# Hybrid transformer layer combining windowed attention, gated convolution and modulated merge projections

A Trainium2 kernel in Tile, and a series of changes to it. Each change is traced through the code, then its result is given.

The kernel runs the input projection in two halves of 1024 prompt tokens, the first half also carrying the 8 sample tokens; each quad of `quads[p]` forms two output tiles on the TensorEngine through a Strassen-type scheme over split fp32r operands. Python generators in four lanes (`rows_lane`, `at_lane`, `mix_lane`, `smp_lane`) trace row stores, attention, convolution norm, the combination of heads and the sample work between the products. The `clock` numbers decide when the lanes and `conv_lane` take their next steps; names in `done`, `zdone` and `tiles_done` decide what may be traced, and `flush()` issues the stores deferred by `later`. Intermediate tensors go through DRAM tiles such as `sg_d`, `zq_d` and `og_d`, and tracked accesses to tiles produce the waits between engines and DMAs. A last phase reads `og_d`, `cg_d`, `tm_d` and `tn_d`, applies the output projections and stores `y_prompt` and `y_sample`.

## The inputs

The reference program's inputs, by name, type and shape:

~~~text
x_prompt: float32 [1, 2048, 1024]
x_sample: float32 [8, 1, 1024]
c_prompt: float32 [1, 1024]
c_sample: float32 [8, 1024]
cache_kv_w128: float32 [8, 128, 2, 4, 128]
cache_kv_w512: float32 [8, 512, 2, 4, 128]
cache_kv_w2048: float32 [8, 1024, 2, 4, 128]
state_conv: float32 [8, 30, 512]
w_c: float32 [1024, 3072]
b_c: float32 [3072]
w_in: float32 [1024, 8704]
b_in: float32 [8704]
conv_w: float32 [31, 512]
conv_b: float32 [512]
conv_norm_g: float32 [512]
conv_norm_b: float32 [512]
w_pa: float32 [512, 1024]
w_pb: float32 [512, 1024]
w_o: float32 [1024, 1024]
ln_g: float32 [1024]
ln_b: float32 [1024]
~~~

## The kernel

This version passes the check below. Parts that the changes do not touch are left out, as marked.

~~~python
import math
from contextlib import ExitStack
import concourse.bass as bass
import concourse.tile as tile
from concourse import mybir
from concourse._compat import with_exitstack
F32 = mybir.dt.float32
F32R = mybir.dt.float32r
AF = mybir.ActivationFunctionType
OP = mybir.AluOpType
AX = mybir.AxisListType
PSUM = bass.MemoryType.PSUM
DRAM = bass.MemoryType.DRAM
P = 128
D = 1024
L = 2048
NB = 8
T = L + NB
KT = D // P
GROUPS = ((128, 1), (512, 4), (2048, 16))
NKEY = (128, 128, 64)
ALPHA = 2.0 ** 0.25
EPS = 1e-5
QSC = 128.0 ** -0.5
BIG = 1e30
C_Q, C_K, C_V, C_GA, C_UA, C_UG, C_GB, C_MA, C_MB = 0, 12, 24, 36, 40, 44, 48, 52, 60
K_ID, K_TB, K_SB, K_OH, K_END = 0, 128, 384, 707, 771
OPS = ("a11", "a12", "s2", "s1", "s3", "s4", "a22")
SUB = 258
def slope(g, j):
    return 2.0 ** (-8.0 * (4 * g + j + 1) / 12.0)
def f32(ap):
    return ap.bitcast(F32)
@with_exitstack
def hybrid_layer(ctx: ExitStack, tc: tile.TileContext, I, O):
    nc = tc.nc
    ctx.enter_context(tc.manual_schedule())
    PE, ACT, DVE, POOL = nc.tensor, nc.scalar, nc.vector, nc.gpsimd
    def ld(out, in_):
        nc.sync.dma_start(out, in_)
    clock = {"pe": 0.0, "dve": 0.0}
    def cost(ap, per=1.17, fix=60):
        n = 1
        for s in ap.shape[1:]:
            n *= s
        clock["dve"] += (fix + per * n) / 1000.0
    def vts(out, a, s1, s2, op0, op1=None):
        cost(out, 0.8)
        if op1 is None:
            DVE.tensor_scalar(out, a, s1, None, op0=op0)
        else:
            DVE.tensor_scalar(out, a, s1, s2, op0=op0, op1=op1)
    def vtt(out, a, b, op):
        cost(out)
        DVE.tensor_tensor(out, a, b, op=op)
    def vstt(out, a, s, b, op0, op1):
        cost(out)
        DVE.scalar_tensor_tensor(out, a, s, b, op0=op0, op1=op1)
    def vred(out, a, op, negate=False):
        cost(a)
        DVE.tensor_reduce(out, a, axis=AX.X, op=op, negate=negate)
    def vcopy(out, a):
        cost(out, 1.0)
        DVE.tensor_copy(out, a)
    post = []
    def later(fn):
        post.append(fn)
    def flush():
        fns, post[:] = post[:], []
        for fn in fns:
            fn()
    def opened(name, **kw):
        cm = tc.tile_pool(name=name, reuse_waits="tile", **kw)
        return cm, cm.__enter__()
    def closed(cm):
        cm.__exit__(None, None, None)
    cst = ctx.enter_context(tc.tile_pool(name="cst", bufs=1))
    dp = ctx.enter_context(tc.tile_pool(name="dp", bufs=1, space=DRAM))
    rw_cm, rw = opened("rw", bufs=1)
    wp_cm, wp = opened("wp", bufs=1)
    hp_cm, hp = opened("hp", bufs=1)
    psA_cm = tc.tile_pool(name="psA", bufs=1, space=PSUM)
    psA = psA_cm.__enter__()
    def ps(tag, shape=(P, 512)):
        return psA.tile(list(shape), F32, name="ps_" + tag, tag=tag, bufs={"S": 3}.get(tag, 1))
    ident = cst.tile([P, P], F32, name="ident")
    ld(ident, I["consts"][:, K_ID:K_ID + P])
    mhalf = cst.tile([P, 1], F32, name="mhalf")
    DVE.memset(mhalf, -0.5)
    orow = [dp.tile([L, 3, 130], F32, name=f"orow{j}") for j in range(4)]
    zq_d = {(n, h): dp.tile([P, L], F32, name=f"z{n}{h}") for n in "qk" for h in range(12)}
    vr_d = [dp.tile([L, P], F32, name=f"vr{h}") for h in range(12)]
    sg_d = [dp.tile([P, L], F32, name=f"sg{j}") for j in range(4)]
    sb_d = dp.tile([4, P, L], F32, name="sb_d")
    ysp_d = dp.tile([4, P, L], F32, name="ysp_d")
    og_d = dp.tile([4, P, T], F32, name="og_d")
    cg_d = dp.tile([4, P, T], F32, name="cg_d")
    tm_d = dp.tile([8, P, T], F32, name="tm_d")
    tn_d = dp.tile([8, P, T], F32, name="tn_d")
    smp_d = dp.tile([3, 3, 32, P], F32, name="smp_d")
    gate_d = dp.tile([9, D], F32, name="gate_d")
    cT = cst.tile([P, KT, 9], F32, name="cT")
    modT = cst.tile([P, 2, KT, 9], F32, name="modT")
    shT, s1T = modT[:, 0], modT[:, 1]
    bT = cst.tile([P, 92], F32, name="bT")
    hbT = cst.tile([P, 68], F32, name="hbT")
    cwT = cst.tile([P, 4, 34], F32, name="cwT")
    cgb = cst.tile([P, 4, 2], F32, name="cgb")
    cgb4 = cst.tile([P, 4, 2], F32, name="cgb4")
    sqkv = {n: cst.tile([P, 3, 32], F32, name="s" + n) for n in "qkv"}
    sga = cst.tile([P, 4, NB], F32, name="sga")
    sgb = cst.tile([P, 4, NB], F32, name="sgb")
    sua = cst.tile([P, 4, NB], F32, name="sua")
    sug = cst.tile([P, 4, NB], F32, name="sug")
    us = cst.tile([P, 4, NB], F32, name="us")
    sm_ = cst.tile([P, 16, NB], F32, name="smg")
    ysS = cst.tile([P, 4, NB], F32, name="ysS")
    oT = cst.tile([P, 4, NB], F32, name="oT")
    utail = cst.tile([P, 4, 30], F32, name="utail")
    A = {}
    def new_op(n):
        A[n] = hp.tile([P, 2, 4, 2 * SUB], F32R, name="A" + n, tag="A" + n)
    for n in OPS:
        new_op(n)
    def tiles_of():
        heads = [(g, j) for j in range(4) for g in range(2)] + [(2, j) for j in range(4)]
        t = [(kind,) + h for h in heads for kind in "vkq"]
        z = [(t[2 * n], t[2 * n + 1]) for n in range(18)]
        U = [(("ua", i, 0), ("ug", i, 0)) for i in range(4)]
        GB = [(("gb", i, 0), ("gb", i + 1, 0)) for i in (0, 2)]
        GA = [(("ga", i, 0), ("ga", i + 1, 0)) for i in (0, 2)]
        M = [(("ma", i, 0), ("mb", i, 0)) for i in range(8)]
        front = [x for i in range(4) for x in [U[i]] + z[3 * i:3 * i + 3]]
        return [front + z[12:] + GB + GA + M, front + GB + GA + z[12:] + M]
    quads = tiles_of()
    stream = [(p, n) for p in range(2) for n in range(len(quads[p]))]
    def col_of(t):
        kind, a, b = t
        if kind in "qkv":
            return {"q": C_Q, "k": C_K, "v": C_V}[kind] + 4 * a + b
        return {"ga": C_GA, "ua": C_UA, "ug": C_UG, "gb": C_GB, "ma": C_MA, "mb": C_MB}[kind] + a
    raws = {}
    def w_load(s, e):
        if s >= len(stream):
            return
        p, n = stream[s]
        for x in range(2):
            col = col_of(quads[p][n][x])
            r = raws[s, e, x] = rw.tile([P, 4, P], F32, name="raw", tag="raw", bufs=8)
            ld(r, I["w_in"][:, col * P:(col + 1) * P].rearrange("(k e p) n -> p e k n", e=2, p=P)[:, e])
    bops = {}
    split_no = [0]
    on_dve = [2]
    def w_make(s, n):
        def split(r):
            t = bops[s, n] = bp.tile([P, 2, 4, P], F32R, name="bop", tag="bop", bufs=nbop[0])
            ACT.activation(t[:, 0], r, AF.Copy)
            split_no[0] += on_dve[0]
            eng = POOL
            if split_no[0] >= 7:
                split_no[0] -= 7
                eng = DVE
                cost(r)
            eng.tensor_tensor(t[:, 1], r, f32(t[:, 0]), op=OP.subtract)
        def sub(out, a, b):
            vtt(out, a, b, OP.subtract)
        R = lambda e, x: raws[s, e, x]
        if n == "b11":
            split(R(0, 0))
        elif n == "b21":
            split(R(1, 0))
            sub(R(0, 0), R(0, 1), R(0, 0))
        elif n == "T2":
            t2 = rw.tile([P, 4, P], F32, name="t2", tag="t2")
            sub(t2, R(1, 1), R(0, 0))
            split(t2)
            sub(R(1, 0), R(1, 0), t2)
        elif n == "T1":
            split(R(0, 0))
            sub(R(0, 1), R(1, 1), R(0, 1))
        elif n == "T3":
            split(R(0, 1))
        elif n == "b22":
            split(R(1, 1))
        else:
            split(R(1, 0))
            for k in [k for k in raws if k[0] == s]:
                raws.pop(k)
    nbop = [6]
    st_cm, st = opened("st", bufs=1, side="right")
    ctok = st.tile([9, D], F32, name="ctok", tag="ctok")
    nc.scalar.dma_start(ctok[0:1, :], I["c_prompt"])
    nc.scalar.dma_start(ctok[1:9, :], I["c_sample"])
    wcs, xs = {}, {}
    def wc_load(b, h, k):
        wcs[b, h, k] = st.tile([P, 4, 256], F32, name="wc", tag="wc", bufs=6)
        ld(wcs[b, h, k], I["w_c"][k * 512:(k + 1) * 512, h * D + b * 256:h * D + (b + 1) * 256].rearrange("(k p) n -> p k n", p=P))
    def x_load(b):
        xs[b] = st.tile([P, 8, 256], F32, name="xs", tag="xs", bufs=2)
        ld(xs[b], I["x_prompt"][0, 0:1024, b * 256:(b + 1) * 256].rearrange("(t p) n -> p t n", p=P))
    HK = ((0, 0), (0, 1), (1, 0), (1, 1))
    for h, k in HK:
# ... lines 203 to 206 left out
    bnat = st.tile([92, P], F32, name="bnat")
    nc.scalar.dma_start(bnat[0:68, :], I["b_in"].rearrange("(n p) -> n p", p=P))
    nc.scalar.dma_start(bnat[68:92, :], I["b_c"].rearrange("(n p) -> n p", p=P))
    cwn = st.tile([34, 512], F32, name="cwn", tag="cwn")
# ... lines 211 to 217 left out
    xsm = st.tile([9, D], F32, name="xsm", tag="ctok")[:NB]
    nc.scalar.dma_start(xsm, I["x_sample"].rearrange("b s d -> b (s d)"))
    mbias = st.tile([P, 2, KT], F32, name="mbias")
# ... lines 221 to 244 left out
    def mod_finish(b, pmod):
        mrow = st.tile([34, 512], F32, name="mrow", tag="cwn")[0:9]
        DVE.tensor_copy(mrow, pmod)
        pt = ps("S", (P, 2, 2, 18))
        for x in range(4):
            PE.transpose(pt[:, x // 2, x % 2, 0:9], mrow[:, x * P:(x + 1) * P], ident[:9, :9])
        m = modT[:, :, 2 * b:2 * b + 2, :]
        DVE.tensor_tensor(m, pt[:, :, :, 0:9], mbias[:, :, 2 * b:2 * b + 2][:, :, :, None].to_broadcast([P, 2, 2, 9]), op=OP.add)
    def subs_view(t):
        return t.rearrange("p (s n) -> p s n", n=SUB)
# ... lines 255 to 266 left out
    def prep_mod(b, pxs, pq):
        F = {}
        hs = st.tile([P, 2, NB], F32, name="hs", tag="hs", bufs=2)
        DVE.tensor_tensor(hs, pq, s1T[:, 2 * b:2 * b + 2, 1:9], op=OP.mult)
        DVE.tensor_tensor(hs, hs, shT[:, 2 * b:2 * b + 2, 1:9], op=OP.add)
        for t in range(2):
            for e in range(2):
                kt = 2 * b + e
                f = F[t, e] = st.tile([P, 2 * SUB], F32, name=f"f{t}{e}", tag=f"f{t}{e}")
# ... lines 276 to 283 left out
        for n in ("s1", "s2", "s3", "s4"):
            f[n] = st.tile([P, 2 * SUB], F32, name="f" + n, tag="f" + n)
# ... lines 286 to 306 left out
    class Lane:
        def __init__(self):
            self.work, self.ready = [], 0.0
        def add(self, gen):
            self.work.append(gen)
        def step(self):
            while self.work:
                try:
                    self.ready = clock["pe"] + (next(self.work[0]) or 0.0)
                    return True
                except StopIteration:
                    self.work.pop(0)
            return False
    rows_lane, at_lane, mix_lane, smp_lane = lanes = [Lane() for _ in range(4)]
    conv_lane, done = [], set()
    def mark(gen, *names):
        yield from gen
        done.update(names)
    def run_lanes():
        flush()
        live = [ln for ln in lanes if ln.work]
        if not live:
            return False
        ln = min(live, key=lambda x: x.ready)
        clock["pe"] = max(clock["pe"], ln.ready)
        ln.step()
        return True
    def guard(name):
        while name not in done:
            assert run_lanes() or name in done, name
    def conv_step():
        while conv_lane:
            try:
                next(conv_lane[0])
                return True
            except StopIteration:
                conv_lane.pop(0)
        return False
    def tick():
        flush()
        for ln in lanes:
            if ln.work and clock["pe"] >= ln.ready:
                ln.step()
        clock["dve"] = max(clock["dve"], clock["pe"] - 6)
        while clock["dve"] < clock["pe"] - 1:
            if not conv_step():
                break
    state = {"p": 0}
# ... lines 355 to 367 left out
    MAKE = ({10: (1, "b11"), 11: (1, "b21"), 13: (1, "T2"), 1: (0, "T1"), 2: (0, "T3"), 5: (0, "b22"), 7: (0, "T4")},
            {5: (1, "b11"), 6: (1, "b21"), 0: (-1, "b22"), 1: (0, "T2"), 2: (-1, "T4"), 3: (0, "T1"), 4: (0, "T3")})
    made = set()
    def make(s, n):
        if 0 <= s < len(stream) and (s, n) not in made:
            made.add((s, n))
            w_make(s, n)
    pv = {}
    def after(s, k):
        p = stream[s][0]
        m = MAKE[p].get(k)
        if m and (p == 1 or stream[min(s + m[0], len(stream) - 1)][0] == 0):
            make(s + m[0], m[1])
        if k in (0, 4) and stream[min(s + 1, len(stream) - 1)][0] >= 0:
# ... lines 382 to 385 left out
    def prev_p3(halves=False):
        product("s4", pv["s"], "b22", pv["W"], False, pv["off"], pv["n"], halves)
        pv["evs"][1](pv["W"][:, :pv["n"]], pv["u2"], pv["c"], pv["sub"])
    def prev_p4(halves=False):
        product("a22", pv["s"], "T4", pv["X"], False, pv["off"], pv["n"], halves)
        pv["evs"][0](pv["X"][:, :pv["n"]], None, pv["c"] + 1, pv["sub"])
        fn = pv["done"]
        pv.clear()
        if fn:
            fn()
    def quad(s, evs, done_fn):
# ... lines 397 to 401 left out
        for sub in range(subs):
            off = sub * SUB
            k0 = 7 * sub
            X = ps(banks[0])
            banks.reverse()
            product("a11", s, "b11", X, True, off, n, hv)
            c1 = wp.tile([P, 512], F32, name="c1", tag="c1")[:, :n]
            ACT.activation(c1, X[:, :n], AF.Copy)
            after(s, k0)
            Y = ps("Y")
# ... lines 412 to 418 left out
            u2 = wp.tile([P, 512], F32, name="u2", tag="u2", bufs=2)[:, :n]
# ... lines 420 to 424 left out
            W = ps("W")
# ... lines 426 to 428 left out
            u3 = wp.tile([P, 512], F32, name="c1", tag="c1")[:, :n]
            ACT.activation(u3, X[:, :n], AF.Copy)
            evs[1](W[:, :n], u3, c + 1, sub)
            pv.update(s=s, W=W, X=X, u2=u2, evs=evs, c=c, sub=sub, off=off, n=n, done=done_fn if sub == subs - 1 else None)
            after(s, k0 + 6)
    def drain():
        if pv:
            make(pv["s"], "b22")
            make(pv["s"], "T4")
            prev_p3()
            prev_p4()
    def span(c, sub):
        if state["p"] == 0:
            return 256 * sub, 256, slice(4 * (c % 2) + 2 * sub, 4 * (c % 2) + 2 * sub + 2)
        return 0, 512, None
    def out_of(dst, a, u, bias):
        if u is None:
            ACT.activation(dst, a, AF.Identity, bias=bias)
        else:
            vstt(dst, a, bias, u, OP.add, OP.add)
    def samples_of(dst, src, sm, n):
        if sm is not None:
            POOL.tensor_copy(dst, src[:, n:n + 2])
    staged = []
    def stage():
        while len(staged) >= nstage[0] and not staged[-nstage[0]][1]:
            flush()
            if not staged[-nstage[0]][1]:
                clock["pe"] += 0.2
                rows_lane.step()
        del staged[:-nstage[0]]
        t = wp.tile([P, 512], F32, name="zst", tag="zst", bufs=nstage[0])
        staged.append([t, False])
        return t
    def gone(t):
        for x in staged:
            if x[0] is t:
                x[1] = True
    def store(dst, t, n):
        def fn():
            ld(dst, t[:, :n])
            gone(t)
        later(fn)
    def kv_rows(which, g, j, hi, t, t0, n, at):
        m = n // P
        keep = GROUPS[g][0]
        while clock["pe"] < at:
            yield 0.3
        pt = ps("S")
# ... lines 478 to 485 left out
        def out():
            if which:
                ld(vr_d[hi][t0:t0 + n, :].rearrange("(k p) d -> p k d", p=P), rv)
            if k0 < m:
                o = O[f"kv_w{keep}_prompt"][0, t0 + k0 * P - L + keep:t0 + n - L + keep, which, j, :]
                ld(o.rearrange("(k p) d -> p k d", p=P), rv[:, k0:])
            gone(r)
        later(out)
        yield 0.0
    def ev_qkv(kind, g, j):
# ... lines 496 to 498 left out
        def ev(a, u, c, sub):
# ... lines 500 to 504 left out
            t0 = c * 512 + n0
            rows = kind == "v" or kind == "k" and t0 + n > L - GROUPS[g][0]
            if kind != "v":
                later(lambda: (ld(zq_d[kind, hi][:, t0:t0 + n], t[:, :n]), None if rows else gone(t)))
# ... lines 509 to 511 left out
    def ev_merge(dst_d, d, x, col):
        def ev(a, u, c, sub):
            n0, n, sm = span(c, sub)
            t = stage()
            if u is None:
                ACT.activation(t[:, :n], a[:, :n], AF.Tanh, bias=hbT[:, col:col + 1], scale=0.5)
                if sm is not None:
                    out_of(sm_[:, 8 * x + d, sm], a[:, n:n + 2], None, bT[:, col:col + 1])
            else:
# ... lines 521 to 526 left out
    def ev_gate(dst, kept, j, col):
        b = bT[:, col:col + 1]
        def ev(a, u, c, sub):
            n0, n, sm = span(c, sub)
            t = stage()
            th = wp.tile([P, 512], F32, name="th", tag="th", bufs=1)[:, :n]
# ... lines 533 to 539 left out
    def ev_glu(i, ca, cg, ut):
        avs, ths = {}, {}
        def glu(x):
            if x in avs and x in ths:
                uv, t = avs.pop(x), ths.pop(x)
                vstt(uv, t[:, :uv.shape[1]], 1.0, uv, OP.add, OP.mult)
                gone(t)
        def ev_a(a, u, c, sub):
# ... lines 548 to 552 left out
            else:
                vtt(uv, a[:, :n], u[:, :n], OP.add)
                ACT.activation(uv, uv, AF.Identity, bias=hbT[:, ca:ca + 1], scale=0.5)
            if sm is not None:
                out_of(sua[:, i, sm], a[:, n:n + 2], None if u is None else u[:, n:n + 2], bT[:, ca:ca + 1])
            avs[c, sub] = uv
            glu((c, sub))
        def ev_g(a, u, c, sub):
            n0, n, sm = span(c, sub)
            t = stage()
            m = n if sm is None else n + 2
            out_of(t[:, :m], a[:, :m], u[:, :m], bT[:, cg:cg + 1])
            samples_of(sug[:, i, sm], t, sm, n)
            ACT.activation(t[:, :n], t[:, :n], AF.Tanh, scale=0.5)
            ths[c, sub] = t
            glu((c, sub))
        return ev_a, ev_g
    def rows_bcast(ap, n):
        return ap.rearrange("(o n) -> o n", o=1).to_broadcast([n, ap.shape[0]])
    def rstd_of(sm, m):
        POOL.tensor_scalar(sm[:m, 2:3], sm[:m, 1:2], EPS, None, op0=OP.add)
        POOL.tensor_tensor(sm[:m, 2:3], sm[:m, 2:3], mhalf[:m], op=OP.pow)
    def conv(cv, i, u):
        p = state["p"]
        y = cv.tile([P, 1024], F32, name="y", tag="y", bufs=2)
# ... lines 578 to 584 left out
        later(lambda: ld(ysp_d[i, :, 1024 * p:1024 * p + 1024], y))
        done.add(("conv", p, i))
    def u_rows(i, u, cv):
        yield 2.0
# ... lines 589 to 594 left out
        later(lambda: (ld(O["conv_prompt"][0, :, i * P:(i + 1) * P], e[:30, 0:P]),
                       ld(O["conv_sample"][:, 29, i * P:(i + 1) * P], e[:NB, P:2 * P]), gone(e)))
        done.add(("urows", i))
        yield 0.0
    def conv_samples(cv):
        while ("conv", 0, 3) not in done:
            yield 2.0
        ld(O["conv_sample"][:, 0:29, :], I["state_conv"][:, 1:30, :])
        sv = cv.tile([P, 1054], F32, name="u", tag="u", bufs=2)[:120, :1024].rearrange("p (h n) -> p h n", h=2)
        ld(sv, I["state_conv"].rearrange("(h b) t n -> (b t) h n", h=2))
        th = cv.tile([P, 1024], F32, name="y", tag="y", bufs=2)
# ... lines 606 to 622 left out
    def stats(cv, px, m, out):
        sm = cv.tile([P, 4], F32, name="lnm", tag="lnm", bufs=4)
        st6 = cv.tile([P, 6], F32, name="ln6", tag="ln6", bufs=2)
# ... lines 626 to 632 left out
    def swish(pt, yv, i):
        ACT.activation(yv, pt, AF.Tanh, bias=cgb[:, i, 1:2], scale=cgb[:, i, 0:1])
        vts(pt, pt, cgb4[:, i, 0:1], cgb4[:, i, 1:2], OP.mult, OP.add)
        vstt(yv, yv, 1.0, pt, OP.add, OP.mult)
    def norm_samples(cv):
        nrm = cv.tile([P, 1024], F32, name="y", tag="y", bufs=2)[:NB, 0:512]
# ... lines 639 to 649 left out
    def conv_norm(cv):
        p = state["p"]
        while not (all(("conv", p, i) in done for i in range(4)) and ("gb", p) in done):
            yield 2.0
        pieces, yl = list(range(4 * p, 4 * p + 4)), {}
        def load(x):
            t = yl[x] = cv.tile([P, 1054], F32, name="u", tag="u", bufs=2)[:, :1024].rearrange("p (i n) -> p i n", i=4)
            ld(t, ysp_d[:, :, 256 * x:256 * x + 256].rearrange("i p n -> p i n"))
        load(pieces[0])
        yield 5.0
        for x in pieces:
            y = yl.pop(x)
            sg = cv.tile([P, 1024], F32, name="y", tag="y", bufs=2).rearrange("p (i n) -> p i n", i=4)
            ld(sg, sb_d[:, :, 256 * x:256 * x + 256].rearrange("i p n -> p i n"))
            nrm = cv.tile([P, 1024], F32, name="y", tag="y", bufs=2).rearrange("p (k n) -> p k n", k=2)
# ... lines 665 to 685 left out
            later(lambda y=y, x=x: ld(cg_d[:, :, 256 * x:256 * x + 256].rearrange("i p n -> p i n"), y))
        done.add(("norm", p))
    def s_attn(rs, stg, y3):
        y2 = rs.tile([P, 2112], F32, name="y2")
        nat = [y2[:32, 384 * n:384 * (n + 1)].rearrange("p (g d) -> p g d", g=3) for n in range(3)]
        SC = y2[:, 1152:1248].rearrange("p (g r) -> p g r", g=3)
        PT = y2[:, 1248:1344].rearrange("p (g r) -> p g r", g=3)
        Sr = y2[:32, 1344:1667]
        SB = y2[:32, 1667:1990]
        ms = y2[:32, 1990:1998]
        OH = y2[:, 2000:2064].rearrange("p (b m) -> p b m", b=NB)
# ... lines 697 to 711 left out
        def rows(g, w, b0, nb):
            v = caches[g][b0:b0 + nb, 0:NKEY[g] * GROUPS[g][1]:GROUPS[g][1], w, :, :]
            return v.rearrange("b r j d -> r b (j d)")
        def k_load(i):
            g, b2 = work[i]
            h = i % 2
            kk = y3[:NKEY[g], h * D:(h + 1) * D]
            ld(kk.rearrange("p (b x) -> p b x", b=2), rows(g, 0, 2 * b2, 2))
            qq = stg[:NKEY[g], h * D:(h + 1) * D]
            ld(qq, rows_bcast(smp_d[0, g, 8 * b2:8 * b2 + 8, :].rearrange("r d -> (r d)"), NKEY[g]))
            return kk, qq
# ... lines 723 to 734 left out
        def v_load(b):
            t = (y3, stg)[b % 2][:, 0:1536].rearrange("p (g x) -> p g x", g=3)
            for g in range(3):
                ld(t[:NKEY[g], g:g + 1, :], rows(g, 1, b, 1))
            return t
# ... lines 740 to 766 left out
        def collect(b, t):
            PE.matmul(po, OH[:, b, :], t[:, 0, :], start=b == 0, stop=b == NB - 1)
            clock["pe"] += 0.86
            if b + 2 < NB:
                vt.append(v_load(b + 2))
        held = []
        for b in range(NB):
            if not vt:
                collect(*held.pop(0))
            t = vt.pop(0)
# ... lines 777 to 803 left out
        def g_load(x):
            n, kt = work[x]
            ld(raw[x % 4], I["w_c"][kt * P:(kt + 1) * P, 2 * D + n * 512:2 * D + (n + 1) * 512])
# ... lines 807 to 825 left out
    def samples():
        while ("at", 0) not in done or not all((0, n, 2, 3) in tiles_done for n in "qkv"):
            yield 2.0
        rs = enter("rs")
        stg = rs.tile([P, 2080], F32, name="stg")
        y3 = rs.tile([P, 2048], F32, name="y3")
        yield from gate_rows(stg, y3)
        yield from s_attn(rs, stg, y3)
        leave("rs")
        while ("norm", 0) not in done:
            yield 1.0
        leave("cv0")
        yield from prep_second(enter("fp"))
        done.add("prep")
    def sample_gates():
        th = wp.tile([P, 16, NB], F32, name="sth")
        ACT.activation(th, sm_, AF.Tanh, scale=0.5)
        for x, d in enumerate((tm_d, tn_d)):
            ld(d[:, :, L:T].rearrange("d p b -> p d b"), th[:, 8 * x:8 * x + 8, :])
        t4 = wp.tile([P, 2, 4, NB], F32, name="sth4")
        ACT.activation(t4[:, 0], sga, AF.Tanh, scale=0.5)
        vstt(sga, t4[:, 0], 1.0, sga, OP.add, OP.mult)
        vtt(oT, oT, sga, OP.mult)
        ld(og_d[:, :, L:T].rearrange("j p b -> p j b"), oT)
        ACT.activation(t4[:, 1], sgb, AF.Tanh, scale=0.5)
        vtt(sgb, sgb, ysS, OP.mult)
        vstt(sgb, t4[:, 1], 1.0, sgb, OP.add, OP.mult)
        ld(cg_d[:, :, L:T].rearrange("j p b -> p j b"), sgb)
    F1 = {}
    def prep_second(fp):
        for n in ("a11", "a12", "s3", "a22", "s2"):
            F1[n] = fp.tile([P, 4, 512], F32, name="F" + n)
        work = [(b, t, h) for b in range(4) for t in range(2) for h in range(2)]
        xt = {}
        def xl(k):
            b, t, h = work[k]
            t0 = 1024 + 512 * t + 256 * h
            xt[k] = fp.tile([P, 2, 256], F32, name="x1", tag="x1", bufs=2)
            ld(xt[k], I["x_prompt"][0, t0:t0 + 256, b * 256:(b + 1) * 256].rearrange("(t p) n -> p t n", p=P))
# ... lines 865 to 887 left out
    def split_second(n):
        f = F1[{"s1": "a11", "s4": "a12"}.get(n, n)]
        new_op(n)
        for b in range(4):
            H, Lo = (A[n][:, x, b, 0:512] for x in range(2))
            if n == "s1":
                vtt(f[:, b], f[:, b], F1["s2"][:, b], OP.add)
            elif n == "s4":
                vtt(f[:, b], f[:, b], F1["s2"][:, b], OP.subtract)
            ACT.activation(H, f[:, b], AF.Copy)
            eng = POOL if b % 2 else DVE
            if eng is DVE:
                cost(f[:, b])
            eng.tensor_tensor(Lo, f[:, b], f32(H), op=OP.subtract)
# ... lines 902 to 913 left out
    def orow_ap(g, j, blks):
        b0, nb = blks[0][0], len(blks)
        if g == 0:
            return orow[j][:].rearrange("(n q) g x -> q n g x", q=P)[:, b0:b0 + nb, g, :]
        if g == 1:
            r0, c0 = b0
            return orow[j][:].rearrange("(c q r) g x -> c q r g x", c=4, r=4)[c0, :, r0:r0 + nb, g, :]
        return orow[j][:].rearrange("(q r) g x -> q r g x", r=16)[:, b0:b0 + nb, g, :]
    def segs(blks):
        o, s = [], 0
        for b, prev in blks:
            o.append((b, prev, s))
            s += 2 if prev else 1
        return o
    def attention(ra, g, j, p, tab, gap, loads):
        bts = batches(g, p)
        stt = {}
        th = ra.tile([P, 256], F32, name="tabh", tag="tabh")
        ACT.activation(th, tab, AF.Copy, scale=slope(g, j) * GROUPS[g][1])
        Q, K, V = loads["q"], loads["k"], loads["v"]
        def q_of(b):
            if g == 0:
                return Q[:, (b - 8 * p) * P:(b - 8 * p + 1) * P]
            if g == 1:
                r, c = b[0], b[1] - 2 * p
                return Q[:, 512 * c + r:512 * (c + 1):4]
            return Q[:, b::16]
        def k_of(b, w):
            if g == 0:
                e = 512 + (b - 8 * p + 1) * P
                return K[:, e - w * P:e]
            if g == 1:
                r, c = b[0], b[1] - 2 * p
                return K[:, 512 * (c + 2 - w) + r:512 * (c + 2):4]
            return K[:, b::16]
        def v_of(b, prev=0):
            if g == 0:
                return V[:, 4 + b - 8 * p - prev, :]
            if g == 1:
                return V[:, 4 * (b[1] - 2 * p + 1 - prev) + b[0], :]
            return V[:, b, :]
        def s_qk(i):
            S = ps("S", (P, 4, P))
            sg = segs(bts[i])
            for b, prev, s in sg:
                w = 2 if prev else 1
                PE.matmul(S[:, s:s + w, :], q_of(b), k_of(b, w), start=True, stop=True)
                clock["pe"] += 0.215 if prev or g == 2 else 0.112
            X = ra.tile([P, 4, P], F32, name="X", tag="X")
            mz = ra.tile([P, 4, 2], F32, name="mz", tag="mz", bufs=4)
# ... lines 964 to 978 left out
        def s_tr(i):
# ... lines 980 to 985 left out
            Y = ra.tile([P, 4, P], F32, name="Y", tag="Y")
            ACT.activation(Y[:, :ns, :], pt[:, :ns, :], AF.Copy)
            stt[i][0] = Y
        def s_pv(i):
            Y, mz = stt.pop(i)
            nb = len(bts[i])
            U = ps("U", (P, 4, P))
            for n, (b, prev, s) in enumerate(segs(bts[i])):
                if prev:
                    PE.matmul(U[:, n, :], Y[:, s, :], v_of(b, 1), start=True, stop=False)
                    s += 1
                PE.matmul(U[:, n, :], Y[:, s, :], v_of(b), start=not prev, stop=True)
                clock["pe"] += 0.22 if prev else 0.11
            Uo = ra.tile([P, 4, 130], F32, name="Uo", tag="Uo")
# ... lines 1000 to 1011 left out
    def heads_half(ra, p, gap):
        tab = ra.tile([P, 256], F32, name="tab")
        ld(tab, I["consts"][:, K_TB:K_TB + 256])
        for j in range(4):
            for g in range(2):
                hi = 3 * j + g
                while (p, hi) not in zdone:
                    yield 1.0
                back = (0, (P, 512)[g])[p]
                t0 = 1024 * p
                x = {"q": ra.tile([P, 1024], F32, name="aq", tag="aq"), "k": ra.tile([P, 1536], F32, name="ak", tag="ak"),
                     "v": ra.tile([P, 12, P], F32, name="av", tag="av")}
# ... lines 1024 to 1031 left out
                        ld(x["v"][:, 4 * c:4 * c + 4, :], vr_d[hi][a0:a0 + 512, :].rearrange("(q r) d -> q r d", r=4))
                yield 5.0
                yield from attention(ra, g, j, p, tab, gap, x)
    def heads_long(ra, gap):
        tab = ra.tile([P, 256], F32, name="tab")
        ld(tab, I["consts"][:, K_TB:K_TB + 256])
        for j in range(4):
            hi = 3 * j + 2
            while (1, hi) not in zdone:
                yield 1.0
            x = {n: ra.tile([P, L], F32, name="l" + n, tag="l" + n) for n in "qkv"}
            ld(x["q"], zq_d["q", hi][:])
            ld(x["k"], zq_d["k", hi][:])
            x["v"] = x["v"].rearrange("p (b d) -> p b d", d=P)
            ld(x["v"], vr_d[hi][:].rearrange("(q r) d -> q r d", r=16))
            yield 8.0
            yield from attention(ra, 2, j, 0, tab, gap, x)
            done.add(("head", j))
    def at_first():
        yield from heads_half(enter("at0"), 0, 7.0)
        leave("at0")
        done.add(("at", 0))
    def at_second():
        yield from heads_half(enter("at1"), 1, 6.0)
        leave("at1")
        yield from heads_long(enter("ra"), 5.5)
        leave("ra")
        done.add(("at", 1))
    def combine(cv):
        part = {}
        work = [(j, i) for j in range(4) for i in range(8)]
        def load(x):
            j, i = work[x]
            t = cv.tile([P, 1054], F32, name="u", tag="u", bufs=2)[:, :780]
            o = t.rearrange("p (n g x) -> p n g x", n=2, g=3)
            ld(o.rearrange("p n g x -> p n (g x)"), orow[j][:].rearrange("(n q) g x -> q n (g x)", q=P)[:, 2 * i:2 * i + 2, :])
            sg = cv.tile([P, 1024], F32, name="y", tag="y", bufs=2)
            ld(sg[:, 0:256], sg_d[j][:, 256 * i:256 * i + 256])
            part[x] = o, sg
        def weigh(x):
            o, _ = part[x]
            sm = cv.tile([P, 16], F32, name="cs", tag="cs", bufs=2)
            M, R = sm[:, 0:2], sm[:, 2:4]
            F, Z = (sm[:, x:x + 6].rearrange("p (n g) -> p n g", g=3) for x in (4, 10))
            vred(M, o[:, :, :, 128], OP.min)
            vtt(F, M[:, :, None].to_broadcast([P, 2, 3]), o[:, :, :, 128], OP.subtract)
            ACT.activation(F, F, AF.Exp)
            vtt(Z, F, o[:, :, :, 129], OP.mult)
            vred(R, Z, OP.add)
            DVE.reciprocal(R, R)
            vstt(F, F, 0.5, R[:, :, None].to_broadcast([P, 2, 3]), OP.mult, OP.mult)
            clock["dve"] += 0.8
            for n in range(2):
                ACT.activation(o[:, n, 0, 0:P], o[:, n, 0, 0:P], AF.Copy, scale=F[:, n, 0:1])
            for g in (1, 2):
                for n in range(2):
                    vstt(o[:, n, 0, 0:P], o[:, n, g, 0:P], F[:, n, g:g + 1], o[:, n, 0, 0:P], OP.mult, OP.add)
        def turn(x):
            j, i = work[x]
            o, sg = part.pop(x)
            po = ps("S")[:, :256]
            for n in range(2):
                PE.transpose(po[:, n * P:(n + 1) * P], o[:, n, 0, 0:P], ident)
            clock["pe"] += 0.22
            vtt(sg[:, 512:768], sg[:, 0:256], po, OP.mult)
            later(lambda: ld(og_d[j, :, 256 * i:256 * i + 256], sg[:, 512:768]))
        for x in range(len(work)):
            j, i = work[x]
            while ("head", j) not in done or ("ga", 1) not in done:
                yield 1.0
            load(x)
            yield 2.8
            if x:
                turn(x - 1)
            weigh(x)
            yield 2.6
        yield 2.0
        turn(len(work) - 1)
        done.add("combined")
    zdone = set()
    tiles_done = set()
    open_ = {}
    def evs_of(pair):
        out = []
        for kind, a, b in pair:
            col = col_of((kind, a, b))
            if kind in "qkv":
                out.append(ev_qkv(kind, a, b))
            elif kind in ("ma", "mb"):
                out.append(ev_merge(tm_d if kind == "ma" else tn_d, a, "ma mb".split().index(kind), col))
            elif kind == "ga":
                out.append(ev_gate(sg_d[a][:], sga, a, col))
            else:
                out.append(ev_gate(sb_d[a], sgb, a, col))
        return out
    def enter(name):
        cm, pool = opened(name, bufs=1, side="right")
        open_[name] = cm
        return pool
    def leave(name):
        flush()
        closed(open_.pop(name))
    def rows_done(p, hi):
        zdone.add((p, hi))
        yield 0.0
    def done_of(p, pair, cv, ut):
        kind, a, _ = pair[0]
        def fn():
            for t in pair:
                tiles_done.add((p,) + t)
            for t in pair:
                if t[0] in "qkv" and all((p, x, t[1], t[2]) in tiles_done for x in "qkv") and (p, 3 * t[2] + t[1]) not in queued:
                    queued.add((p, 3 * t[2] + t[1]))
                    rows_lane.add(rows_done(p, 3 * t[2] + t[1]))
            if kind == "ua":
                if p == 0:
                    POOL.tensor_copy(utail[:, a, :], ut[:, 1024:1054])
                else:
                    rows_lane.add(u_rows(a, ut, cv))
                conv_lane.append(conv(cv, a, ut))
            if kind in ("ga", "gb") and a == 2:
                done.add((kind, p))
        return fn
    queued = set()
    for n in ("b11", "b21", "T2"):
        make(0, n)
    s = 0
    for p in range(2):
        state["p"] = p
        cv = enter(f"cv{p}")
        at_lane.add(at_first() if p == 0 else at_second())
        if p == 0:
            mix_lane.add(conv_samples(cv))
            mix_lane.add(norm_samples(cv))
            mix_lane.add(conv_norm(cv))
            smp_lane.add(samples())
        else:
            mix_lane.add(conv_norm(cv))
            mix_lane.add(combine(cv))
        for n, pair in enumerate(quads[p]):
            kind, a, b = pair[0]
            ut = None
            if kind == "ua":
                if a >= 2:
                    while ("conv", p, a - 2) not in done:
                        conv_step()
                    if p:
                        guard(("urows", a - 2))
                ut = cv.tile([P, 1054], F32, name="u", tag="u", bufs=2)
                if p == 0:
                    POOL.memset(ut[:, 0:30], 0.0)
                else:
                    POOL.tensor_copy(ut[:, 0:30], utail[:, a, :])
                evs = ev_glu(a, col_of(pair[0]), col_of(pair[1]), ut)
            else:
                evs = evs_of(pair)
            if p == 0 and n == len(quads[0]) - 1:
                def second(nme):
                    guard("prep")
                    split_second(nme)
                for k, nme in ((9, "a11"), (10, "a12"), (11, "s2")):
                    at_tick[s, k] = lambda nme=nme: second(nme)
            quad(s, evs, done_of(p, pair, cv, ut))
            s += 1
        drain()
        if p == 0:
            flush()
            closed(bp_cm)
            bp_cm, bp = opened("bp1", bufs=1)
            nbop[0] = 4
            make(s, "b11")
            make(s, "b21")
            for nme in OPS[3:]:
                split_second(nme)
            sample_gates()
            leave("fp")
    while run_lanes():
        pass
    flush()
    leave("cv1")
    closed(bp_cm)
    closed(hp_cm)
    closed(wp_cm)
    closed(rw_cm)
    psA_cm.__exit__(None, None, None)
    rc = ctx.enter_context(tc.tile_pool(name="rc", bufs=1, side="right"))
    psC = ctx.enter_context(tc.tile_pool(name="psC", bufs=4, space=PSUM))
    bH, bL, oH, oL = (rc.tile([P, 4, 264], F32R, name=n) for n in ("bH", "bL", "oH", "oL"))
    yH, yL = (rc.tile([P, 8, 264], F32R, name=n) for n in ("yH", "yL"))
    gate, lng, lnb = (rc.tile([P, D], F32, name=n) for n in ("gate", "lng", "lnb"))
    def evt(tag="ev", bufs=2):
        return rc.tile([P, 512], F32, name=tag, tag=tag, bufs=bufs)
    wC = {}
    pieces = []
    for nm, k0, tag in (("w_pa", 0, 0), ("w_pb", 0, 1), ("w_o", 0, 2), ("w_o", 4, 3)):
        for k in range(4):
            pieces.append((nm, k0 + k, tag, k))
    praw = {}
    def xbuf():
        return rc.tile([P, D], F32, name="xr", tag="xr", bufs=3)
    def p_load(x):
        nm, kt, tag, k = pieces[x]
        praw[x] = xbuf()
        ld(praw[x], I[nm][kt * P:(kt + 1) * P, :])
    def p_split(x):
        nm, kt, tag, k = pieces[x]
        if k == 0:
            wC[tag] = tuple(rc.tile([P, 4, D], F32R, name=f"wc{tag}{n}") for n in "HL")
        H, Lo = (t[:, k, :] for t in wC[tag])
        r = praw.pop(x)
        ACT.activation(H, r, AF.Copy)
        (DVE if k % 2 and x < 8 else POOL).tensor_tensor(Lo, r, f32(H), op=OP.subtract)
        if x + 3 < len(pieces):
            p_load(x + 3)
    ocr = {}
    def oc_load(cc, z):
        t0, n = 256 * cc, 256 if cc < 7 else 264
        r = ocr[z] = rc.tile([P, 4, 264], F32, name="ocr", tag="ocr", bufs=2)
        ld(r[:, :, :n], (og_d, cg_d)[z][:].rearrange("j p t -> p j t")[:, :, t0:t0 + n])
    def oc_split(cc, z):
        n = 256 if cc < 7 else 264
        (H, Lo), r = ((oH, oL), (bH, bL))[z], ocr.pop(z)
        ACT.activation(H[:, :, :n], r[:, :, :n], AF.Copy)
        (DVE, POOL)[z].tensor_tensor(Lo[:, :, :n], r[:, :, :n], f32(H[:, :, :n]), op=OP.subtract)
    def m_load(cc, h):
        t0, n = 256 * cc, 256 if cc < 7 else 264
        out = []
        for src in (tm_d, tn_d):
            t = rc.tile([P, 4, 264], F32, name="mrg", tag="mrg", bufs=4)
            ld(t[:, :, :n], src[4 * h:4 * h + 4, :, t0:t0 + n].rearrange("d p t -> p d t"))
            out.append(t)
        return out
    oc_load(0, 0)
    for x in range(3):
        p_load(x)
    oc_load(0, 1)
    oc_split(0, 0)
    oc_split(0, 1)
    for x in range(8):
        p_split(x)
    mg = m_load(0, 0)
    toks = [(t * P, P) for t in range(16)] + [(L, NB)]
    xt = {}
    def xr_load(t):
        t0, m = toks[t]
        b = xbuf()[:m]
        ld(b, I["x_prompt"][0, t0:t0 + m, :] if m == P else I["x_sample"].rearrange("b s d -> b (s d)"))
        xt[t] = b
    def epilogue(t, py, gt):
        t0, m = toks[t]
        x = xt.pop(t)
        st = rc.tile([P, 2, 6], F32, name="st", tag="st", bufs=2)
        sm = rc.tile([P, 4], F32, name="lnm", tag="lnm", bufs=4)
# ... lines 1285 to 1304 left out
        def store():
            ld(dst, x)
            if t + 3 < len(toks):
                xr_load(t + 3)
        def finish(eng):
            eng.tensor_tensor(x, x, lng[:m], op=OP.mult)
            eng.tensor_tensor(x, x, lnb[:m], op=OP.add)
            later(store)
        return finish
    def w_o(d):
        return [w[:, d % 4, :] for w in wC[2 + d // 4]]
    ysm = rc.tile([P, 8, 16], F32R, name="ysm")
    plo = []
    def sample_products():
        vcopy(ysm[:, :, 0:NB], yH[:, :, 256:264])
        vcopy(ysm[:, :, NB:], yL[:, :, 256:264])
        ps2 = [psC.tile([16, 512], F32, name="py", tag="py") for _ in range(2)]
# ... lines 1322 to 1327 left out
        pr = rc.tile([P, 4, 264], F32, name="ocr", tag="ocr", bufs=2).rearrange("p d n -> p (d n)")
# ... lines 1329 to 1333 left out
    for cc in range(8):
        n = 256 if cc < 7 else 264
        mgn = []
        for d in range(8):
            pp = [psC.tile([P, 512], F32, name="pab", tag="pab") for _ in range(2)]
# ... lines 1339 to 1366 left out
            if d == 2:
# ... lines 1368 to 1370 left out
                else:
                    gs = rc.tile([P, 4, 264], F32, name="ocr", tag="ocr", bufs=2).rearrange("p d n -> p (d n)")[:NB, :D]
# ... lines 1373 to 1377 left out
        for t in (2 * cc, 2 * cc + 1):
            c0 = (t % 2) * P
            py = [psC.tile([P, 512], F32, name="py", tag="py") for _ in range(2)]
# ... lines 1381 to 1401 left out
_INS = ["x_prompt", "x_sample", "c_prompt", "c_sample", "cache_kv_w128", "cache_kv_w512", "cache_kv_w2048", "state_conv",
        "w_c", "b_c", "w_in", "b_in", "conv_w", "conv_b", "conv_norm_g", "conv_norm_b", "w_pa", "w_pb", "w_o", "ln_g",
        "ln_b"]
_OUTS = [("y_prompt", (1, L, D)), ("y_sample", (NB, 1, D)), ("kv_w128_prompt", (1, 128, 2, 4, 128)),
# ... lines 1406 to 1423 left out
def kernel(**inputs):
# ... lines 1425 to 1430 left out
    I = {n: nc.dram_tensor(n, a.shape, mybir.dt.from_np(a.dtype), kind="ExternalInput").ap() for n, a in arrays.items()}
    O = {n: nc.dram_tensor(n, s, F32, kind="ExternalOutput").ap() for n, s in _OUTS}
# ... lines 1433 to 1437 left out
~~~

## The check

Each version is built for the chip and then run in the instruction-level simulator with its race detector on. The run must end, and the outputs must be finite and agree with the reference within bounds. A version can fail by a data race (a PSUM bank conflict among them), a semaphore race, a deadlock, NaN or inf, wrong values, a read of memory that it has not written, or a refusal by the build. The simulator fills memory that was never written with NaN and refuses most reads of bytes that still belong to an earlier tile. Tile gives a tile its slot at its first write; tiles of one tag take their slots in the order in which the code first writes them, while other ready work may be reordered; a deadlock over slots is found when the kernel is built.

## Change 1, to the kernel above

~~~diff
--- before.py
+++ after.py
@@ -131,7 +131,7 @@
         GA = [(("ga", i, 0), ("ga", i + 1, 0)) for i in (0, 2)]
         M = [(("ma", i, 0), ("mb", i, 0)) for i in range(8)]
         front = [x for i in range(4) for x in [U[i]] + z[3 * i:3 * i + 3]]
-        return [front + z[12:] + GB + GA + M, front + GB + GA + z[12:] + M]
+        return [front + z[12:] + GB + GA + M, front + GB + z[12:] + GA + M]
     quads = tiles_of()
     stream = [(p, n) for p in range(2) for n in range(len(quads[p]))]
     def col_of(t):
~~~

In the second half the two attention-gate quads (`GA`) move from before the last six `z` quads to after them, ahead of `M`. Two things are to be checked: whether `combine` loads a block of `sg_d` only after `ev_gate` has stored it, and whether `heads_long` loads `zq_d` and `vr_d` only after every store for that head has been issued.

`combine` reads `sg_d[j][:, 256 * i:256 * i + 256]` in `load`, behind a loop that spins while `("ga", 1)` is not in `done`. `done_of` adds that name for `a == 2`, the second `GA` quad, and `prev_p4` calls the function after that quad's last evaluator call. A store is issued there or held in `post`, and `tick` and `run_lanes` call `flush()` before they step a lane. Both quads' stores are traced before the load, which waits on them through the tracked tile. `GA` now stands at quads 24 and 25 of 34, counted from 0, inside the loop, so the name does arrive.

`heads_long` spins until `(1, hi)` is in `zdone`. `fn` queues `rows_done` only when the head's q, k and v tiles are all in `tiles_done`; the `zq_d` stores entered `post` during the evaluator calls before that. `kv_rows` follows `later(out)` with `yield 0.0`, so a `flush()` precedes its lane's next generator. None of these tests counts quads, so starting `z[12:]` two quads sooner leaves them intact.

Verdict: it passes the check.

Result: the version passed the check.

## Change 2, to the kernel above

~~~diff
--- before.py
+++ after.py
@@ -1100,7 +1100,7 @@
             while ("head", j) not in done or ("ga", 1) not in done:
                 yield 1.0
             load(x)
-            yield 2.8
+            yield 3.5
             if x:
                 turn(x - 1)
             weigh(x)
~~~

The pause in `combine` between `load(x)` and the `turn(x - 1)` and `weigh(x)` that follow grows from 2.8 to 3.5 on the emission clock. Two things are to be checked: whether the two-buffer `u` and `y` tags of `cv` are still refilled only after their earlier readers are emitted, and whether `combine` still finishes every block before `leave("cv1")`.

`load(x)` takes one `u` tile and one `y` tile, so with two buffers blocks `x - 1` and `x` are alive together and block `x + 1` takes the slots of `x - 1`. The readers of block `x - 1` are `weigh(x - 1)`, one round earlier, and `turn(x - 1)`, traced just after the pause. Both stand ahead of `load(x + 1)` in the generator. The `og_d` store that `turn` defers sits in `post` when `yield 2.6` ends the step, and `tick` and `run_lanes` call `flush()` before the lane steps again. `load(0)` comes before the first changed pause, so nothing ahead of it moves.

The yielded number only sets `self.ready`. `run_lanes` raises `clock["pe"]` to the chosen lane's `ready`, so no pause can hold a lane back for good. `while run_lanes():` ends only when no lane has work, which covers all 32 blocks and the closing `turn(len(work) - 1)`. `leave("cv1")` comes after that and flushes before it closes the pool.

Verdict: it passes the check.

Result: the version passed the check.

## Change 3, on top of change 2

~~~diff
--- before.py
+++ after.py
@@ -131,7 +131,7 @@
         GA = [(("ga", i, 0), ("ga", i + 1, 0)) for i in (0, 2)]
         M = [(("ma", i, 0), ("mb", i, 0)) for i in range(8)]
         front = [x for i in range(4) for x in [U[i]] + z[3 * i:3 * i + 3]]
-        return [front + z[12:] + GB + GA + M, front + GB + GA + z[12:] + M]
+        return [front + z[12:] + GB + GA + M, front + GB + z[12:] + GA + M]
     quads = tiles_of()
     stream = [(p, n) for p in range(2) for n in range(len(quads[p]))]
     def col_of(t):
@@ -1104,7 +1104,7 @@
             if x:
                 turn(x - 1)
             weigh(x)
-            yield 2.6
+            yield 3.5
         yield 2.0
         turn(len(work) - 1)
         done.add("combined")
@@ -1196,6 +1196,7 @@
         drain()
         if p == 0:
             flush()
+            sample_gates()
             closed(bp_cm)
             bp_cm, bp = opened("bp1", bufs=1)
             nbop[0] = 4
@@ -1203,7 +1204,6 @@
             make(s, "b21")
             for nme in OPS[3:]:
                 split_second(nme)
-            sample_gates()
             leave("fp")
     while run_lanes():
         pass
~~~

The second half's `GA` quads move behind `z[12:]`, the later pause in `combine` becomes 3.5, and `sample_gates()` moves ahead of closing `bp_cm`. Two things are to be checked: whether `sm_`, `sga`, `sgb`, `ysS` and `oT` are complete where `sample_gates` now reads them, and whether `combine` loads `sg_d` only after `ev_gate` has stored it.

Between the old and the new place of `sample_gates()` stand `closed(bp_cm)`, the opening of `bp1`, two `make` calls and four `split_second` calls for `OPS[3:]`. As printed, these write `bop`, `raws`, `F1` and `A` tiles; none steps a lane or names `sm_`, `sga`, `sgb`, `ysS` or `oT`. Those five are `cst` tiles. The first half's evaluator calls end in `drain()`, ahead of both places. The last quad's `second` entries hold `guard("prep")`; `samples` adds `"prep"` after `s_attn` and after `("norm", 0)`, and `norm_samples` precedes `conv_norm` in `mix_lane`. The call reads complete values, into `sth` and `sth4` of `wp`, a pool that is open at both places.

`combine` still spins until `("ga", 1)` is in `done`. That name comes from the second `GA` quad, now number 25 of 34, counted from 0, after its evaluator calls, and every lane step has a `flush()` in front. The `sg_d` stores are therefore traced before `load`. The pause of 3.5 only raises the lane's `ready`.

Verdict: it passes the check.

Result: the version passed the check.

## Change 4, on top of change 2

~~~diff
--- before.py
+++ after.py
@@ -1097,7 +1097,7 @@
             later(lambda: ld(og_d[j, :, 256 * i:256 * i + 256], sg[:, 512:768]))
         for x in range(len(work)):
             j, i = work[x]
-            while ("head", j) not in done or ("ga", 1) not in done:
+            while ("head", j) not in done:
                 yield 1.0
             load(x)
             yield 3.5
~~~

The wait in `combine` ahead of `load(x)` now tests only `("head", j)` and no longer `("ga", 1)`. Two things are to be checked: whether the order `GB + GA + z[12:]` in `quads[1]` makes a finished long head imply finished `GA` quads, and whether the `sg_d` stores deferred through `later` are flushed before `load` reads those columns.

`quads[1]` holds 16 quads of `front`, then `GB` at 16 and 17, `GA` at 18 and 19, and `z[12:]` from 20. Head `(2, 0)` has its v and k tiles in quad 20 and its q tile in quad 21. `pv` holds one pending sub-block, and `prev_p4` clears it and calls its done function, so these functions run in quad order. `("ga", 1)` is added for quad 19 before `fn` can queue `rows_done(1, 2)`. `heads_long` needs `(1, 2)` in `zdone` before it loads head 0, adds `("head", 0)` only after `attention`, and takes the other heads later in the same generator. Whenever `("head", j)` is present, the dropped test is already satisfied, and the loop exits on the same step.

The evaluator calls of quads 18 and 19 precede that `fn`, so any `sg_d` store they defer is in `post` by then. `heads_long` still passes `yield 8.0` before `("head", 0)`, and every lane step has a `flush()` ahead of it. The first half's columns were stored in pass 0, so `load` finds both halves.

Verdict: it passes the check.

Result: the version passed the check.
